# A change to a kernel

A Trainium2 kernel in raw Bass. Each change is traced through the code before it is run; then its result is given, and at the end why.

## The inputs

From the reference program:

~~~python
D_MODEL = 1024
BATCH = 1
SEQ = 512
DEPTH = 1
HEAD_DIM = 64
NSA_HEADS = D_MODEL // (2 * HEAD_DIM)
NSA_KV_GROUPS = max(1, NSA_HEADS // 4)
NSA_HPG = NSA_HEADS // NSA_KV_GROUPS
NSA_CMP_LEN = 32
NSA_CMP_STRIDE = 16
NSA_CMP_HID = 128
NSA_SEL_BLOCK = 64
NSA_SEL_TOP = 16
NSA_WINDOW = 512
NSA_Q_CHUNK = 64
MOBA_HEADS = D_MODEL // (2 * HEAD_DIM)
MOBA_BLOCK = 256
MOBA_TOP = 3
MOBA_Q_CHUNK = 32
N_EXPERTS = 32
TOP_K = 4
D_FF = 1024
SWIGLU_LIMIT = 7.0
SWIGLU_ALPHA = 1.702
MOE_BLOCK = 128
EPS = 1e-6
NEG = -1e30
FORCE_SCORE = 1e4
NSA_W = NSA_HEADS * HEAD_DIM
NSA_KV_W = NSA_KV_GROUPS * HEAD_DIM
MOBA_W = MOBA_HEADS * HEAD_DIM
MIX_W = NSA_W + MOBA_W
IN_WIDTHS = (NSA_W, NSA_KV_W, NSA_KV_W, NSA_KV_W, NSA_KV_W, NSA_KV_W, NSA_KV_W,
             3 * NSA_HEADS, MOBA_W, MOBA_W, MOBA_W)
IN_W = sum(IN_WIDTHS)
_gather_blocks = jax.vmap(jax.vmap(lambda blocks, idx: blocks[idx]))
MIX_WIDTH = D_MODEL
DA_HEADS = 4
DA_QK_DIM = 64
DA_V_DIM = 2 * DA_QK_DIM
def setup_inputs(seed=0):
    out = dict(first_inputs(seed))
    for name, value in second_inputs(seed + 1).items():
        if name != "x":
            out[name + "_2"] = value
    return out
def setup_inputs(seed=0):
    import zlib
    import numpy as np
    out = dict(_drawn_inputs(seed))
    spreads = {}
    factors = {'ada_b': 3.011,
     'ln1_g': 8.0,
     'ln2_g': 4.075,
     'nsa_q_gain': 8.0,
     'nsa_k_gain': 8.0,
     'nsa_cmp_pos': 3.671,
     'moba_q_gain': 8.0,
     'moba_k_gain': 8.0,
     'router_b': 4.09,
     'exp_b1': 8.0,
     'exp_b2': 8.0,
     'norm_w_2': 3.894,
     'q_norm_w_2': 8.0,
     'k_norm_w_2': 8.0,
     'lambda_q1_2': 8.0,
     'lambda_k1_2': 8.0,
     'lambda_q2_2': 5.86,
     'lambda_k2_2': 4.655,
     'subln_w_2': 8.0}
    for name, (base, spread) in spreads.items():
        noise = np.random.default_rng([zlib.crc32(name.encode()), seed]).standard_normal(out[name].shape)
        drawn = base * np.exp(spread * noise) if base else spread * noise
        out[name] = jnp.asarray(drawn.astype(out[name].dtype))
    for name, factor in factors.items():
        out[name] = (out[name] * factor).astype(out[name].dtype)
    return out
~~~

## The kernel

This version passes the check below. Parts that the changes do not touch are left out, as marked.

~~~python
from contextlib import ExitStack
import concourse.bass as bass
from concourse import mybir
F32 = mybir.dt.float32
I32 = mybir.dt.int32
U32 = mybir.dt.uint32
ALU = mybir.AluOpType
ACT = mybir.ActivationFunctionType
X = mybir.AxisListType.X
P = 128
S = 512
D = 1024
# ... lines 13 to 18 left out
CMP_N = 32
CMP_L, CMP_STRIDE = 32, 16
NEXP, TOPK, FF = 32, 4, 1024
CAP = 128
# ... lines 23 to 40 left out
    at, before = FIRST_SLOT, {}
    for name, part, n in plan:
        before[name, part] = at
# ... lines 44 to 46 left out
    after = [("w_in_2", i, 1) for i in range(14)] + [("w_out_2", i, 1) for i in range(4)]
    at = moe + SLOTS * NEXP
    for name, part, n in after:
        before[name, part] = at
# ... lines 51 to 53 left out
    quads = [4] + [4, 2, 3] * 3 + [3, 2, 3] * 7 + [2]
# ... lines 55 to 61 left out
def two_block_layer(nc, x, vec_rows_in, misc_in, ada_w, w_in, nsa_cmp_pos, nsa_cmp_w1, nsa_cmp_w2, w_out, router_w,
                    exp_w1, exp_b1, exp_w2, exp_b2, w_in_2, w_out_2, out):
    PLAN, AFTER, PLACE, MOE0 = chunk_plan()
    QUADS, RANK_AT = expert_places()
    ROWS_BY = [QUAD * sum(QUADS[:n]) for n in range(NEXP + 1)]
    PARTS_BY = [sum(QUADS[:n]) for n in range(NEXP + 1)]
    h2_dram = nc.dram_tensor("h2_rows", (S, D), F32, kind="Internal").ap()
    y_dram = nc.dram_tensor("expert_sums", (JUNK + CAP, D), F32, kind="Internal").ap()
    with ExitStack() as ctx:
# ... lines 71 to 74 left out
        bank = [ctx.enter_context(nc.psum_tensor(f"bank{i}", [P, 512], F32)) for i in range(8)]
        ring = sb("ring", [P, SLOTS, 8, SW])
        ringf = ring[:, :, :, :].rearrange("p s k c -> p (s k c)")
        resT = sb("resT", [P, ND, S])
# ... lines 79 to 85 left out
        mod = sb("mod", [P, 48])
# ... lines 87 to 136 left out
        xgT = [room(1024 + D * n, [ND, CAP]) for n in range(2)]
# ... lines 138 to 140 left out
        route = room(4608, [NT, NEXP, 4])
# ... lines 142 to 166 left out
        meta = sb("meta", [P, 4])
# ... lines 168 to 219 left out
        xt_t, xt_ok = sem("xt_t"), sem("xt_ok")
# ... lines 221 to 232 left out
        class BlockSignals:
            def __init__(self, n):
                self.hot, self.idx, self.meta, self.src, self.got, self.xt, self.xt_ok = (
                    sem(n + w) for w in ("hot", "idx", "meta", "src", "got", "xt", "xt_ok"))
                self.u, self.u_in, self.g, self.sig, self.act, self.at, self.at_ok = (
                    sem(n + w) for w in ("u", "u_in", "g", "sig", "act", "at", "at_ok"))
                self.rows, self.dst, self.y, self.y_ok, self.put, self.free = (
                    sem(n + w) for w in ("rows", "dst", "y", "y_ok", "put", "free"))
        main, over = BlockSignals("m_"), BlockSignals("o_")
# ... lines 242 to 250 left out
        b2_t, b2_ok = sem("b2_t"), sem("b2_ok")
# ... lines 252 to 277 left out
        def t_job(name, part, col, dst, g=None, scale=None):
            return dict(kind="T", name=name, part=part, col=col, dst=dst,
                        how="norm" if g is not None else "plain", g=g, scale=scale)
        def v_job(name, part, col, width, i0, dst, how="plain"):
            return dict(kind="V", name=name, part=part, col=col, width=width, i0=i0, dst=dst, how=how,
# ... lines 283 to 285 left out
        nsa_jobs += [dict(kind="G", how="sigmoid", dst=nsa_gate[:, :, :], name=None, g=None, scale=None)]
# ... lines 287 to 406 left out
        def act_project(act, link, jobs, after={}):
# ... lines 408 to 424 left out
        def dve_project(dve, link, jobs, after={}):
            for j in jobs:
                if j["how"] == "plain":
                    dve.wait_ge(z_done, j["at"] + 1)
                    if j["scale"] is not None:
                        ins = dve.tensor_scalar(j["dst"], job_z(j), j["scale"], None, ALU.mult)
                    else:
                        ins = dve.tensor_copy(j["dst"], job_z(j))
                else:
                    dve.wait_ge(z_r, j["r_at"] + 1)
                    if j["how"] == "norm":
                        g = gain[:, j["g"]:j["g"] + 1]
                        refine_root_of(dve, link, job_r(j), mean_bank(j)[:, :], 1.0, sq[j["norm_at"] % 2])
                        ins = dve.scalar_tensor_tensor(out=j["dst"], in0=job_z(j), scalar=g, in1=job_r(j),
                                                       op0=ALU.mult, op1=ALU.mult)
                    elif j["how"] == "silu":
                        ins = dve.tensor_tensor(j["dst"], job_z(j), job_r(j), ALU.mult)
                    else:
                        ins = dve.tensor_copy(j["dst"], job_r(j))
# ... lines 444 to 447 left out
        for br in range(2):
            for h in [0, 4, 1, 5, 2, 6, 3, 7]:
                half = HD * (h // 4)
                for i in range(NT):
                    nsa_steps.append(dict(
# ... lines 453 to 455 left out
                        over=nsa_gate[:, i, 3 * h + br + 1:3 * h + br + 2], dst=omix[:, i, HD * h:HD * h + HD], add=True))
        for h in range(HEADS):
            half = HD * (h % 2)
            for i in range(NT):
                moba_steps.append(dict(
# ... lines 461 to 463 left out
                    over=None, dst=omix[:, i, 512 + HD * h:512 + HD * h + HD], add=False))
        for h in range(4):
            for i in range(NT):
                da_steps.append(dict(
# ... lines 468 to 470 left out
                    bias=bias4[:, h, 384 - P * i:384 - P * i + S], dst=omix[:, i, P * h:P * h + P]))
# ... lines 472 to 554 left out
        def dve_attend(dve, link, steps, beside=False):
            def accumulate(st):
# ... lines 557 to 565 left out
                if st["add"]:
                    ins = dve.scalar_tensor_tensor(out=st["dst"], in0=bank[6 + n % 2][:, st["v0"]:st["v0"] + st["vw"]], scalar=c,
                                                   in1=st["dst"], op0=ALU.mult, op1=ALU.add)
                else:
                    ins = dve.tensor_scalar(st["dst"], bank[6 + n % 2][:, st["v0"]:st["v0"] + st["vw"]], c, None, ALU.mult)
# ... lines 571 to 634 left out
        def dve_da(dve, link):
# ... lines 636 to 645 left out
            def take(st):
                dve.wait_ge(o_done, st["at"] + 1)
                dve.tensor_copy(st["dst"], bank[6 + st["at"] % 2][:, 0:P]).then_inc(o_acc, 1)
# ... lines 649 to 662 left out
        def act_norm(act, link, r):
            for t in range(ND):
# ... lines 665 to 669 left out
                act.activation(sq[t % 2], resT[:, t, :], ACT.Square).then_inc(sq_ok, 1)
# ... lines 671 to 677 left out
        def dve_norm(dve, link, r, scale, done):
            dve.wait_ge(rstd_ok, r + 1)
            refine_root_of(dve, link, rr[0], bank[0][:, :], 1.0 / D, sq[0])
            for t in range(ND):
                dve.scalar_tensor_tensor(out=hT[:, t, :], in0=resT[:, t, :], scalar=scale[:, t:t + 1], in1=rr[0],
# ... lines 683 to 710 left out
        def result_rows(pe, t):
# ... lines 712 to 714 left out
            for i in range(NT):
                mm = pe.transpose(bank[5 + t % 2][:, P * i:P * i + P], resT[:, t, i * P:(i + 1) * P], ident[:, :])
# ... lines 717 to 721 left out
        def dve_out(dve, r, scale, res0):
            for n in range(ND):
                dve.wait_ge(out_t, ND * r + n + 1)
                if scale is None:
                    ins = dve.tensor_tensor(resT[:, n, :], bank[2 + n % 3][:, :], resT[:, n, :], ALU.add)
                else:
                    ins = dve.scalar_tensor_tensor(out=resT[:, n, :], in0=bank[2 + n % 3][:, :],
                                                   scalar=scale[:, n:n + 1], in1=resT[:, n, :], op0=ALU.mult, op1=ALU.add)
                ins.then_inc(res_ok, 1)
        B2_AT = range(10, 10 + ND)
        assert QUADS[-1] == 2
# ... lines 733 to 735 left out
        def _(sp):
            def rows(ap):
                return ap.rearrange("(k p) n -> p k n", p=P)
            def load(name, part, n, m):
# ... lines 740 to 754 left out
                dst = ring[:, slot(n), :, :]
                if name == "ada":
                    sp.dma_start(dst, rows(ada_w[0])[:, :, SW * part:SW * (part + 1)]).then_inc(landed[slot(n)], 16)
                elif name == "q_nsa":
                    for t in range(2):
                        for g in range(2):
                            c0 = HD * (2 * part + t + 4 * g)
                            sp.dma_start(dst[:, :, P * t + HD * g:P * t + HD * (g + 1)], rows(w_in[0])[:, :, c0:c0 + HD])\
                              .then_inc(landed[slot(n)] if (t, g) == (1, 1) else q_in, 16)
                elif name == "cmp_w1":
                    sp.dma_start(dst.rearrange("p k c -> p (k c)").rearrange("p (m h) -> p m h", h=P),
                                 nsa_cmp_w1[0, part].rearrange("(m q) h -> q m h", q=P)).then_inc(landed[slot(n)], 16)
                else:
# ... lines 768 to 771 left out
                    sp.dma_start(dst, rows(src[0])[:, :, c0:c0 + SW]).then_inc(landed[slot(n)], 16)
# ... lines 773 to 827 left out
        def _(pool):
# ... lines 829 to 858 left out
            for kv in range(2):
                pool.wait_ge(xt_ok, ND)
# ... lines 861 to 880 left out
            for n in range(NEXP):
                link(pool.memset(rank_at[:, n:n + 1], float(RANK_AT[n])))
                link(pool.memset(rows_at[:, n:n + 1], float(QUAD * QUADS[n])))
# ... lines 884 to 901 left out
            def put(sg, n, before, dst, quads):
                pool.wait_ge(sg.dst, n)
                for g in range(quads):
                    pool.wait_ge(sg.y_ok, before + (g + 1))
                    pool.sem_inc(waited_pool, 1)
                    pool.indirect_dma_start(y_quarters, bass.IndirectOffsetOnAxis(dst[:, g:g + 1], 0), ybuf[:, g, :],
# ... lines 908 to 914 left out
            fetch(main, 1, QUADS[0])
            pool.wait_ge(main.xt, 2)
            fetch(main, 2, QUADS[1])
            for n in range(NEXP + 1):
                if n + 2 < NEXP:
                    pool.wait_ge(main.xt, 2 * (n + 2))
                    fetch(main, n + 3, QUADS[n + 2])
                if 1 <= n < NEXP:
                    put(main, n, PARTS_BY[n - 1], dst_r[(n - 1) % 4], QUADS[n - 1])
# ... lines 924 to 937 left out
        def _(act):
# ... lines 939 to 952 left out
            for t in range(ND):
                act.wait_ge(xt_t, t + 1)
                act.activation(resT[:, t, :], bank[t % 4][:, :], ACT.Copy).then_inc(xt_ok, 1)
            act.dma_start(gate_w[:, :, :], w_in[0].rearrange("(k p) n -> p k n", p=P)[:, :, 1280:1304]).then_inc(gate_in, 16)
            act.wait_ge(consts, 10)
            act.wait_ge(xt_ok, ND)
# ... lines 959 to 961 left out
            act_shift(act, 0, mod[:, 0:8])
# ... lines 963 to 988 left out
            act_shift(act, 1, mod[:, 24:32])
# ... lines 990 to 1000 left out
            def rows_in(sg, n, to, quads):
                rows = QUAD * quads
                for a in range(2):
                    act.wait_ge(sg.xt, n + (a + 1))
                    act.activation(to[:, 4 * a:4 * a + 4, 0:rows],
                                   bank[6 + a][:, 0:4 * rows].rearrange("p (k q) -> p k q", k=4), ACT.Copy)\
                       .then_inc(sg.xt_ok, 1)
# ... lines 1008 to 1010 left out
            def hidden_in(sg, n, quads):
                for j in range(2):
                    act.wait_ge(sg.at, n + (j + 1))
                    act.activation(actT[:, j, 0:quads, :], bank[6 + j][:, 0:P * quads].rearrange("p (g t) -> p g t", t=P),
                                   ACT.Copy).then_inc(sg.at_ok, 1)
            def rows_done(sg, n, gate, quads):
                act.wait_ge(sg.dst, n)
                act.wait_ge(sg.y, n)
                for g in range(quads):
                    act.activation(ybuf[:, g, :], bank[4 + g // 2][:, SW * (g % 2):SW * (g % 2 + 1)], ACT.Copy,
                                   scale=gate[:, g, 2:3]).then_inc(sg.y_ok, 1)
            rows_in(main, 0, xgT[0], QUADS[0])
            for n in range(NEXP + 1):
                if n >= 1:
                    hidden_in(main, 2 * (n - 1), QUADS[n - 1])
                if n + 1 < NEXP:
                    rows_in(main, 2 * (n + 1), xgT[(n + 1) % 2], QUADS[n + 1])
                if n < NEXP:
                    gates_of(main, n + 1, QUADS[n])
                if n >= 1:
                    if n < NEXP:
                        if n >= 2:
                            act.wait_ge(main.free, n - 1)
                        rows_done(main, n, meta_r[(n - 1) % 4], QUADS[n - 1])
            act.wait_ge(main.dst, NEXP)
            act.wait_ge(main.y, NEXP)
            for g in range(QUADS[-1]):
# ... lines 1038 to 1042 left out
            with act.If(extra > 0):
                with act.Fori(0, extra) as o:
                    rows_in(over, o * 2, xgT[0], 4)
# ... lines 1046 to 1085 left out
        def _(pe):
# ... lines 1087 to 1114 left out
            for t in range(ND):
                if t >= 4:
                    pe.wait_ge(xt_ok, t - 3)
# ... lines 1118 to 1121 left out
            pe.wait_ge(xt_ok, ND)
# ... lines 1123 to 1140 left out
                    mm = pe.matmul(bank[6][:, P + HD * g:P + HD * g + HD], hid4[:, g, :, :].rearrange("p r n -> p (r n)"),
                                   cw2[:, 1, :], start=True, stop=True)
                mm.then_inc(c_pe, 1)
            def keys_turned():
                pe.wait_ge(c_dv, C_KN)
                pe.transpose(bank[5][:, 0:CMP_N], kc_n[:, :], ident[0:CMP_N, 0:CMP_N]).then_inc(c_pe, 1)
            def cmp_scores():
                pe.wait_ge(c_dv, C_KT)
                for g in range(2):
                    for n in range(4 * NT):
                        i, hh = n // 4, n % 4
                        mm = pe.matmul(bank[5 + g][:, CMP_N * n:CMP_N * (n + 1)],
                                       qkT[HD * g:HD * g + HD, hh, i * P:(i + 1) * P], kcT[HD * g:HD * g + HD, :],
                                       start=True, stop=True)
                    mm.then_inc(c_pe, 1)
            pe_project(pe, nsa_jobs, 0, {5: hidden_layer, 6: keys_values, 7: keys_turned, 8: cmp_scores})
            pe.wait_ge(z_free, nsa_jobs[-1]["at"] + 1)
            for g in range(2):
                pe.wait_ge(c_dv, C_P + g)
                for i in range(NT):
                    n = 4 * (NT * g + i)
                    mm = pe.transpose(bank[5 + g][:, P * i:P * i + P], cmp_s[:, n:n + 4, :].rearrange("p h n -> p (h n)"),
                                      ident[:, :])
                mm.then_inc(c_pe, 1)
            for g in range(2):
                pe.wait_ge(c_ac, 5 + g)
                for i in range(NT):
                    mm = pe.matmul(bank[CMP_BANK[i]][:, SW * g:SW * g + SW], cmp_pT[:, g, P * i:P * i + P],
                                   vc_diag[:, g, :], start=True, stop=True)
                    if g == 1:
                        mm.then_inc(c_pe, 1)
            pe_attend(pe, nsa_steps, lambda: pe.wait_ge(c_dv, C_O))
            pe.wait_ge(t_ok, O_NSA)
            pe.wait_ge(o_acc, O_NSA)
            pe_project(pe, moba_jobs,
                       after={moba_jobs[n]["at"]: lambda parts=parts: modulate(parts) for n, parts in MOD_AFTER.items()})
            pe.wait_ge(z_free, moba_jobs[-1]["at"] + 1)
            pe_attend(pe, moba_steps)
            pe.wait_ge(o_acc, O_MOBA)
            pe_out(pe, 0, "w_out", 0)
            pe_norm(pe, 1, [ND - 2, ND - 1])
            pe.wait_ge(rt_in, 16)
            for k in range(ND):
                pe.wait_ge(h_ok, ND + k + 1)
                mm = pe.matmul(bank[6][0:NEXP, :], rw[:, k, :], hT[:, k, :], start=(k == 0), stop=(k == ND - 1))
            mm.then_inc(r_pe, 1)
            pe.wait_ge(lgT_ok, 1)
            for i in range(NT):
                mm = pe.transpose(bank[7][:, NEXP * i:NEXP * (i + 1)], lgT[:, i * P:(i + 1) * P], ident[0:NEXP, 0:NEXP])
            mm.then_inc(r_pe, 1)
            for i in range(NT):
                for a in range(2):
                    if i >= 1:
                        pe.wait_ge(h2_ok, 2 * (i - 1) + a + 1)
                    for k in range(4):
                        mm = pe.transpose(bank[4 + a][:, P * k:P * k + P], hT[:, 4 * a + k, i * P:(i + 1) * P], ident[:, :])
                    mm.then_inc(h2_t, 1)
            pe.wait_ge(sel_ok, 1)
            for i in range(NT):
                for j in range(i + 1):
                    mm = pe.matmul(bank[7][:, NEXP * i:NEXP * (i + 1)], (before_tok if j == i else ones)[:, :],
                                   sel[:, j, :], start=(j == 0), stop=(j == i))
            for j in range(NT):
                mm = pe.matmul(bank[7][0:NEXP, NEXP * NT:NEXP * (NT + 1)], ones[:, 0:NEXP], sel[:, j, :],
                               start=(j == 0), stop=(j == NT - 1))
            for j in range(NT):
                mm = pe.matmul(bank[6][0:NEXP, 0:1], sel[:, j, :], ones[:, 0:1], start=(j == 0), stop=(j == NT - 1))
            mm.then_inc(r_pe, 1)
            def indices(sg, n, route_at, quads):
                rows = QUAD * quads
                pe.wait_ge(sg.hot, n)
                for i in range(NT):
                    mm = pe.matmul(bank[4][0:rows, 0:4], onehot[:, i, 0:rows], route_at[:, i, :], start=(i == 0),
                                   stop=(i == NT - 1))
                mm.then_inc(sg.idx, 1)
            def spread(sg, n, quads):
                rows = QUAD * quads
                pe.wait_ge(sg.meta, n)
                for g in range(quads):
# ... lines 1220 to 1240 stand in the diff
                    for g in range(quads):
                        for c in range(4):
                            mm = pe.matmul(bank[g][QUAD * c:QUAD * (c + 1), :].rearrange("p (h n) -> p h n", h=2),
                                           rowsT[:, k, QUAD * g:QUAD * (g + 1)], w[:, :, SW * c:SW * (c + 1)],
# ... lines 1245 to 1250 stand in the diff
                for q in range(4):
                    wait_slot(8 + q)
                    for j in range(2):
                        w = ring[:, 8 + q, 4 * j:4 * j + 4, :]
                        for g in range(quads):
                            for c in range(4):
                                mm = pe.matmul(bank[4 + g // 2][QUAD * c:QUAD * (c + 1), SW * (g % 2):SW * (g % 2 + 1)],
                                               actT[:, j, g, QUAD * q:QUAD * (q + 1)], w[:, c, :],
                                               start=(q == 0 and j == 0 and g % 2 == 0),
                                               stop=(q == 3 and j == 1 and (g % 2 == 1 or g == quads - 1)),
                                               skip_group_check=True)
                    if used and q < 3:
                        mm.then_inc(w2_used, 1)
                mm.then_inc(sg.y, 1)
            FILLS = [fill_of(MOE0 + s) for s in range(SLOTS)]
            pe.wait_ge(h2_ok, 2 * NT)
            indices(main, 1, route[:, :, 0, :], QUADS[0])
            pe.wait_ge(sel_ok, 2)
            for i in range(NT):
                pe.transpose(bank[2][0:NEXP, i * P:(i + 1) * P], gates[:, i, :], ident[:, :])
            for i in range(NT):
                mm = pe.transpose(bank[3][0:NEXP, i * P:(i + 1) * P], posm[:, i, :], ident[:, :])
            mm.then_inc(r_pe, 1)
            pe.wait_ge(gT_ok, 1)
            pe.wait_ge(turned_ok, 1)
            pe.wait_ge(perm_ok, 1)
            for i in range(NT):
                pe.matmul(bank[5][:, NEXP * i:NEXP * (i + 1)], gatesT[:, i * P:(i + 1) * P], perm[:, :], start=True,
                          stop=True)
            for i in range(NT):
                pe.matmul(bank[5][:, P + NEXP * i:P + NEXP * (i + 1)], posmT[:, i * P:(i + 1) * P], perm[:, :],
                          start=True, stop=True)
            pe.matmul(bank[5][:, 2 * P:2 * P + NEXP], ones[0:NEXP, :], perm_id[:, :], start=True, stop=True)
            pe.matmul(bank[5][:, 2 * P + NEXP:2 * P + 2 * NEXP], ones[0:NEXP, :], perm_n[:, :], start=True, stop=True)              .then_inc(r_pe, 1)
            turn_rows(main, 16, QUADS[0])
            pe.wait_ge(repl_ok, 1)
            spread(main, 1, QUADS[0])
            indices(main, 2, route[:, :, 1, :], QUADS[1])
# ... lines 1289 to 1324 stand in the diff
                    if n + 2 < NEXP:
                        pe.wait_ge(main.meta, n + 3)
                    pe.wait_ge(main.at_ok, 2 * n)
                    second_layer(main, QUADS[n - 1], wait_slot, True)
            pe.wait_ge(main.u_in, NEXP)
            pe.wait_ge(main.at_ok, 2 * NEXP)
            pe.wait_ge(hot_last_ok, 1)
            pe.wait_ge(y_last_ok, QUADS[-1])
            for j in range(2):
                for g in range(QUADS[-1]):
                    for c in range(4):
                        rows = slice(QUAD * c, QUAD * (c + 1))
                        mm = pe.matmul(bank[2 * c + j][:, :], y_last[rows, g, P * j:P * (j + 1)], hot_last[rows, g, :],
                                       start=(g == 0), stop=(g == QUADS[-1] - 1))
                mm.then_inc(last_t, 1)
            pe.wait_ge(last_ok, ND)
            pe.wait_ge(r_dv, 1)
            extra = pe.value_load(extra_i[0:1, 0:1], min_val=0, max_val=31)
            with pe.If(extra > 0):
                with pe.Fori(0, extra) as o:
                    indices(over, o + 1, route_o, 4)
                    spread(over, o + 1, 4)
                    turn_rows(over, o * 16 + 16, 4)
                    pe.wait_ge(over.xt_ok, o * 2 + 2)
                    pe.wait_ge(over_in, o * (16 * SLOTS) + 16 * SLOTS)
                    first_layer(over, xgT[0], 4, lambda s: None, False)
                    turn_hidden(over, o + 1, 4)
                    pe.wait_ge(over.at_ok, o * 2 + 2)
                    pe.wait_ge(over.dst, o + 1)
                    second_layer(over, 4, lambda s: None, False)
                    pe.wait_ge(over.y_ok, o * 4 + 4)
            pe.matmul(bank[2][:, 510:512], ident[:, :], ident[:, 0:2], start=True, stop=True).then_inc(over_done, 1)
            for i in range(NT):
                pe.wait_ge(y_in[i], 16)
                for t in range(ND):
                    mm = pe.transpose(bank[t][:, i * P:(i + 1) * P], y_rows[i][:, P * t:P * (t + 1)], ident[:, :])
                mm.then_inc(y_used, 1)
            pe.wait_ge(res_ok, ND + 1)
            pe_norm(pe, 2)
            pe_project(pe, da_jobs, 2 * ND)
            pe.wait_ge(z_free, da_jobs[-1]["at"] + 1)
            pe_da(pe)
            pe.wait_ge(o_acc, O_DA)
            pe_project(pe, ret_jobs)
            pe.wait_ge(z_free, ret_jobs[-1]["at"] + 1)
            def ret_values(h):
                for i in range(NT):
                    for kt in range(NT):
                        if i == 0:
                            pe.wait_ge(rt_d, 4 * h + kt + 1)
                        if kt == 0 and h >= 1:
                            pe.wait_ge(rt_rd, 4 * (h - 1) + i + 1)
                        mm = pe.matmul(bank[4 + i][:, 0:P], ret_s[h % 2][:, kt, i * P:(i + 1) * P],
                                       vtok[:, kt, P * h:P * (h + 1)], start=(kt == 0), stop=(kt == NT - 1))
                    mm.then_inc(rt_pv, 1)
            for h in range(4):
                half = HD * (h % 2)
                for kt in range(NT):
                    if h >= 1:
                        pe.wait_ge(rt_d, 4 * (h - 1) + kt + 1)
                    pe.matmul(bank[kt][:, :], qkT[half:half + HD, 2 + h // 2, kt * P:(kt + 1) * P],
                              qkT[half:half + HD, h // 2, :], start=True, stop=True).then_inc(rt_s, 1)
                if h >= 1:
                    ret_values(h - 1)
            ret_values(3)
            pe.wait_ge(rt_m, 4)
            pe_out(pe, 1, "w_out_2", 2 * ND)
            for t in (ND - 2, ND - 1):
                result_rows(pe, t)
        @block.vector
        def _(dve):
            count = [0]
            def link(ins):
                count[0] += 1
                ins.then_inc(dv, 1)
                dve.wait_ge(dv, count[0])
            def bc(ap, shape):
                return ap.to_broadcast(shape)
            dve.wait_ge(vec_t, 1)
            g2 = bank[0][:, 80:86].rearrange("p (a b) -> p a b", b=2)
# ... lines 1405 to 1420 left out
            link(dve.tensor_tensor(mod[:, 0:16], bank[5][:, 0:16], vecs[:, 0:16], ALU.add))
            dve.scalar_tensor_tensor(out=a1, in0=mod[:, 8:16], scalar=1.0, in1=vecs[:, 48:56],
# ... lines 1423 to 1425 left out
            def lay_out():
                dve.wait_ge(turned, 4 * 16)
                for kv in range(2):
                    for r in range(2):
                        for g in range(2):
# ... lines 1431 to 1433 left out
                            dst = cmp_in[kv][lanes, :, CMP_N * g:CMP_N * g + CMP_N - 1]
                            dve.tensor_copy(dst[:, 0:8, :], z[:, :, 0:CMP_N - 1])
                            dve.tensor_copy(dst[:, 8:16, :], z[:, :, 1:CMP_N])
# ... lines 1437 to 1518 left out
            link(dve.tensor_tensor(mod[:, 16:48], bank[5][:, 16:48], vecs[:, 16:48], ALU.add))
            dve.scalar_tensor_tensor(out=a2, in0=mod[:, 32:40], scalar=1.0, in1=vecs[:, 56:64],
# ... lines 1521 to 1523 left out
            dve_out(dve, 0, mod[:, 16:24], 0)
# ... lines 1525 to 1562 left out
            dve.tensor_scalar(route[:, :, :, 0], tb, -float(S), None, ALU.add)
            dve.tensor_copy(route[:, :, :, 1], tb)
            dve.tensor_copy(route[:, :, 0:1, 2], gates[:, :, 0:1])
            link(dve.memset(route[:, :, :, 3], 1.0))
            dve.wait_ge(r_pe, 3)
            link(dve.scalar_tensor_tensor(out=posm, in0=bank[7][:, 0:NT * NEXP].rearrange("p (i e) -> p i e", e=NEXP),
                                          scalar=1.0, in1=sel, op0=ALU.add, op1=ALU.mult))
            dve.tensor_scalar(posm, posm, -1.0, None, ALU.add).then_inc(pos_ok, 1)
            dve.wait_ge(pos_ok, 1)
            def settle(sg, ins):
                if sg is main:
                    link(ins)
                else:
                    dve.drain()
            def who(sg, base, at, rows):
                dve.tensor_tensor(onehot[:, :, 0:rows], bc(base.unsqueeze(1), [P, NT, rows]), bc(at, [P, NT, rows]),
                                  ALU.is_equal).then_inc(sg.hot, 1)
            def who_at(n):
                rows = QUAD * QUADS[n]
                who(main, iota_c[:, 0:rows], posp[:, :, n:n + 1], rows)
            def sources(sg, n, rows):
                dve.wait_ge(sg.idx, n)
                dve.tensor_copy(meta[0:rows, :], bank[4][0:rows, 0:4]).then_inc(sg.meta, 1)
                dve.wait_ge(sg.meta, n)
                if sg is main and n >= 2:
                    dve.wait_ge(main.got, 16 * (n - 1))
                dve.tensor_scalar(src_i[0:rows, :], meta[0:rows, 0:1], float(S), None, ALU.add).then_inc(sg.src, 1)
            def targets(sg, n, to, dst, quads):
                dve.wait_ge(sg.rows, n)
                settle(sg, dve.tensor_copy(to[:, 0:quads, :], bank[4][:, 16:16 + 4 * quads].rearrange("p (g c) -> p g c", c=4)))
                settle(sg, dve.tensor_tensor(dst_f[:, 0:quads], to[:, 0:quads, 3], slot_row[:, 0:quads], ALU.mult))
                settle(sg, dve.scalar_tensor_tensor(out=dst_f[:, 0:quads], in0=to[:, 0:quads, 1], scalar=4.0,
                                                    in1=dst_f[:, 0:quads], op0=ALU.mult, op1=ALU.subtract))
                dve.tensor_tensor(dst[:, 0:quads], dst_f[:, 0:quads], slot_base[:, 0:quads], ALU.add).then_inc(sg.dst, 1)
            def biases(sg, e):
                settle(sg, dve.tensor_copy(b1_one.unsqueeze(2), b1T[:, :, bass.ds(e, 1)]))
                settle(sg, dve.transpose(b1_rows.rearrange("p (k q) -> p k q", q=QUAD),
                                         bc(b1_one.unsqueeze(2), [P, 16, QUAD])))
            def swiglu(sg, n, quads):
                for g in range(quads):
                    ins = dve.tensor_tensor(u_in[:, g, :], bank[g][:, :], b1_rows, ALU.add)
                ins.then_inc(sg.u_in, 1)
                dve.wait_ge(sg.u_in, n)
                dve.tensor_scalar(g_t[:, 0:quads, :], u_in[:, 0:quads, 0:SW], LIMIT, None, ALU.min).then_inc(sg.g, 1)
                settle(sg, dve.tensor_scalar(l_t[:, 0:quads, :], u_in[:, 0:quads, SW:2 * SW], LIMIT, -LIMIT, ALU.min, ALU.max))
                dve.wait_ge(sg.g, n)
                settle(sg, dve.scalar_tensor_tensor(out=l_t[:, 0:quads, :], in0=l_t[:, 0:quads, :], scalar=1.0,
                                                    in1=g_t[:, 0:quads, :], op0=ALU.add, op1=ALU.mult))
                dve.wait_ge(sg.sig, n)
                if sg is main and n >= 2:
                    dve.wait_ge(main.at, 2 * (n - 1))
                dve.tensor_tensor(act_t[:, 0:quads, :], l_t[:, 0:quads, :], s_t[:, 0:quads, :], ALU.mult)\
                   .then_inc(sg.act, 1)
            who(main, iota_c[:, 0:QUAD * QUADS[0]], posm[:, :, 0:1], QUAD * QUADS[0])
            dve.tensor_copy(cnt_col[:, :], bank[6][0:NEXP, 0:1])
            dve.scalar_tensor_tensor(out=key_row[:, :], in0=bank[7][0:NEXP, NEXP * NT:NEXP * (NT + 1)], scalar=float(NEXP),
                                     in1=tie_row[:, :], op0=ALU.mult, op1=ALU.add)
            link(dve.scalar_tensor_tensor(out=key_col[:, :], in0=bank[6][0:NEXP, 0:1], scalar=float(NEXP),
                                          in1=tie_col[:, :], op0=ALU.mult, op1=ALU.add))
            link(dve.tensor_scalar(key_row[:, :], key_row[:, :], key_col[:, 0:1], None, ALU.is_gt))
            link(dve.tensor_reduce(rank_col[:, :], key_row[:, :], X, ALU.add))
            link(dve.tensor_scalar(perm[:, :], rank_at[:, :], rank_col[:, 0:1], None, ALU.is_equal))
            dve.tensor_scalar(perm_id[:, :], perm[:, :], tok_id[0:NEXP, 0:1], None, ALU.mult)
            dve.tensor_scalar(perm_n[:, :], perm[:, :], cnt_col[:, 0:1], None, ALU.mult).then_inc(perm_ok, 1)
            sources(main, 1, QUAD * QUADS[0])
            dve.wait_ge(r_pe, 4)
            dve.tensor_copy(gatesT, bank[2][0:NEXP, :]).then_inc(gT_ok, 1)
            dve.wait_ge(r_pe, 5)
            dve.tensor_copy(order_i[0:1, :], bank[5][0:1, 2 * P:2 * P + NEXP]).then_inc(order_ok, 1)
            link(dve.tensor_copy(posp[:, :, :], bank[5][:, P:2 * P].rearrange("p (i e) -> p i e", e=NEXP)))
            dve.tensor_copy(route[:, :, 1:NEXP, 2],
                            bank[5][:, 0:P].rearrange("p (i e) -> p i e", e=NEXP)[:, :, 1:NEXP])
            who_at(1)
            dve.tensor_copy(order_f[:, :], bank[5][:, 2 * P:2 * P + NEXP])
            link(dve.tensor_tensor(cnt[:, 0, :], bank[5][:, 2 * P + NEXP:2 * P + 2 * NEXP], rows_at[:, :], ALU.subtract))
            link(dve.tensor_scalar(cnt[:, 1, :], cnt[:, 0, :], 0.0, None, ALU.is_gt))
            for m in range(1, 4):
                link(dve.scalar_tensor_tensor(out=cnt[:, 1, :], in0=cnt[:, 0, :], scalar=float(CAP * m), in1=cnt[:, 1, :],
                                              op0=ALU.is_gt, op1=ALU.add))
            link(dve.tensor_tensor_scan(cnt[:, 2, :], ones[:, 0:NEXP], cnt[:, 1, :], 0.0, ALU.mult, ALU.add))
            dve.memset(o_cell[:, 0:1], 0.0)
            dve.tensor_copy(extra_i[0:1, 0:1], cnt[0:1, 2, NEXP - 1:NEXP]).then_inc(r_dv, 1)
            dve.wait_ge(main.idx, 2)
            targets(main, 1, meta_r[0], dst_r[0], QUADS[0])
            sources(main, 2, QUAD * QUADS[1])
            who_at(2)
# ... lines 1649 to 1659 stand in the diff
                    e = dve.value_load(order_i[0:1, n:n + 1], min_val=0, max_val=NEXP - 1)
                biases(main, e)
                if n + 2 < NEXP:
                    dve.wait_ge(main.idx, n + 3)
                if n + 1 < NEXP:
                    targets(main, n + 2, meta_r[(n + 1) % 4], dst_r[(n + 1) % 4], QUADS[n + 1])
                if n + 2 < NEXP:
# ... lines 1667 to 1672 stand in the diff
            for g in range(QUADS[-1]):
                for i in range(NT):
                    ins = dve.tensor_scalar(hot_last[:, g, P * i:P * (i + 1)], iota_c[:, :], float(P * i), to_last[:, g, 1:2],
                                            ALU.add, ALU.is_equal)
            ins.then_inc(hot_last_ok, 1)
            dve.wait_ge(b2_ok, ND)
            for j in range(2):
                dve.wait_ge(last_t, j + 1)
                for t in range(j, ND, 2):
                    dve.scalar_tensor_tensor(out=resT[:, t, :], in0=bank[t][:, :], scalar=mod[:, 40 + t:41 + t],
                                             in1=resT[:, t, :], op0=ALU.mult, op1=ALU.add).then_inc(last_ok, 1)
            dve.wait_ge(last_ok, ND)
            dve.wait_ge(main.free, NEXP - 1)
            extra = dve.value_load(extra_i[0:1, 0:1], min_val=0, max_val=31)
            with dve.If(extra > 0):
                with dve.Fori(0, extra) as o:
                    dve.wait_ge(over.free, o + 1)
                    dve.tensor_scalar(cnt[:, 3, :], cnt[:, 2, :], o_cell[:, 0:1], None, ALU.is_le)
                    dve.drain()
                    dve.tensor_reduce(o_cell[:, 1:2], cnt[:, 3, :], X, ALU.add)
                    dve.tensor_tensor(cnt[:, 3, :], cnt[:, 3, :], cnt[:, 1, :], ALU.mult)
                    dve.drain()
                    dve.tensor_reduce(o_cell[:, 2:3], cnt[:, 3, :], X, ALU.add)
                    dve.drain()
                    dve.tensor_tensor(o_cell[:, 3:4], o_cell[:, 0:1], o_cell[:, 2:3], ALU.subtract)
                    dve.drain()
                    dve.tensor_scalar(o_cell[:, 3:4], o_cell[:, 3:4], float(CAP), None, ALU.mult)
                    dve.tensor_scalar(cnt[:, 3, :], iota_c[:, 0:NEXP], o_cell[:, 1:2], None, ALU.is_equal)
                    dve.drain()
                    dve.tensor_tensor(cnt[:, 0, :], cnt[:, 3, :], rows_at[:, :], ALU.mult)
                    dve.tensor_tensor(cnt[:, 3, :], cnt[:, 3, :], order_f[:, :], ALU.mult)
                    dve.drain()
                    dve.tensor_reduce(o_cell[:, 2:3], cnt[:, 0, :], X, ALU.add)
                    dve.tensor_reduce(order_c[:, :], cnt[:, 3, :], X, ALU.add)
                    dve.drain()
                    dve.tensor_tensor(o_cell[:, 3:4], o_cell[:, 3:4], o_cell[:, 2:3], ALU.add)
                    dve.tensor_copy(pos_i[0:1, 0:1], o_cell[0:1, 1:2])
                    dve.tensor_copy(exp_i[0:1, 0:1], order_c[0:1, :])
                    dve.drain()
                    dve.tensor_scalar(iota_b[:, :], iota_c[:, :], o_cell[:, 3:4], None, ALU.add)
                    dve.tensor_scalar(o_cell[:, 0:1], o_cell[:, 0:1], 1.0, None, ALU.add).then_inc(exp_ok, 1)
                    dve.wait_ge(exp_ok, o + 1)
                    dve.sem_inc(waited_dve, 1)
                    at = dve.value_load(pos_i[0:1, 0:1], min_val=0, max_val=NEXP - 1)
                    of = dve.value_load(exp_i[0:1, 0:1], min_val=0, max_val=NEXP - 1)
                    biases(over, of)
                    dve.tensor_copy(route_o[:, :, :], route[:, :, bass.ds(at, 1), :].rearrange("p i e c -> p i (e c)"))
                    dve.drain()
                    for i in range(NT):
                        ins = dve.tensor_scalar(onehot[:, i, :], iota_b[:, :], posp[:, i, bass.ds(at, 1)], None,
                                                ALU.is_equal)
                    ins.then_inc(over.hot, 1)
                    sources(over, o + 1, CAP)
                    targets(over, o + 1, meta_r[0], dst_r[0], 4)
                    dve.wait_ge(over_in, o * (16 * SLOTS) + 16 * SLOTS)
                    dve.wait_ge(over.u, o + 1)
                    swiglu(over, o + 1, 4)
            dve.wait_ge(y_used, NT)
            for t in range(ND):
                dve.scalar_tensor_tensor(out=resT[:, t, :], in0=bank[t][:, :], scalar=mod[:, 40 + t:41 + t],
                                         in1=resT[:, t, :], op0=ALU.mult, op1=ALU.add).then_inc(res_ok, 1)
            dve.wait_ge(lam_in, 16)
            for m in range(2):
                dve.tensor_tensor_reduce(out=lam_rows[:, 2 * m, :], in0=lam_rows[:, 2 * m, :], in1=lam_rows[:, 2 * m + 1, :],
                                         scale=1.0, scalar=0.0, op0=ALU.mult, op1=ALU.add, accum_out=lam[:, m:m + 1])
            dve.tensor_scalar(subln, subln, 1.0 - LAMBDA_INIT, None, ALU.mult)
            link(dve.tensor_copy(lgam[:, 0, :], ret_decays))
            link(dve.tensor_scalar(lgam[:, 1, :], lgam[:, 0, :], -1.0, None, ALU.mult))
            dve.tensor_tensor(lgam[:, 1, :], lgam[:, 0, :], lgam[:, 1, :], ALU.max).then_inc(g_dv, 1)
            dve.wait_ge(g_ac, 2)
            link(dve.tensor_scalar(lam[:, 4:5], lam[:, 2:3], lam[:, 3:4], LAMBDA_INIT, ALU.subtract, ALU.add))
            dve.tensor_scalar(lam[:, 5:6], lam[:, 4:5], -1.0, None, ALU.mult)
            link(dve.tensor_scalar(lgam[:, 3, :], lgam[:, 2, :], 1.0, None, ALU.add))
            dve.tensor_scalar(lgam[:, 5, :], lgam[:, 3, :], 1.0, None, ALU.is_equal)
            link(dve.tensor_scalar(lgam[:, 3, :], lgam[:, 3, :], -1.0, 1e-30, ALU.add, ALU.max))
            link(dve.reciprocal(lgam[:, 3, :], lgam[:, 3, :]))
            link(dve.tensor_tensor(lgam[:, 3, :], lgam[:, 2, :], lgam[:, 3, :], ALU.mult))
            link(dve.tensor_tensor(lgam[:, 3, :], lgam[:, 3, :], lgam[:, 4, :], ALU.mult))
            link(dve.tensor_tensor(lgam[:, 5, :], lgam[:, 5, :], lgam[:, 2, :], ALU.mult))
# ... lines 1752 to 1834 left out
~~~

## The check

Each version is built for the chip and then run in the instruction-level simulator with its race detector on. The run must end, and the outputs must be finite and agree with the reference within bounds. A version can fail by a data race, a semaphore race, a deadlock, NaN or inf, wrong values, a read of memory that it has not written, or a refusal by the build. The simulator fills memory that was never written with NaN and refuses most reads of bytes that still belong to an earlier tile.

## Change 1, to the kernel above

~~~diff
--- before.py
+++ after.py
@@ -1220,21 +1220,21 @@
                     mm = pe.matmul(bank[4][:, 16 + 4 * g:20 + 4 * g], repl[0:rows, g, :], meta[0:rows, :], start=True,
                                    stop=True)
                 mm.then_inc(sg.rows, 1)
-            def turn_rows(sg, n, quads):
+            def turn_rows(sg, n, quads, halves=range(2)):
                 rows = QUAD * quads
                 pe.wait_ge(sg.got, n)
-                for a in range(2):
+                for a in halves:
                     for k in range(4):
                         mm = pe.transpose(bank[6 + a][:, rows * k:rows * (k + 1)],
                                           xg[0:rows, P * (4 * a + k):P * (4 * a + k + 1)], ident[0:rows, 0:rows])
                     mm.then_inc(sg.xt, 1)
-            def turn_hidden(sg, n, quads):
+            def turn_hidden(sg, n, quads, halves=range(2)):
                 pe.wait_ge(sg.act, n)
-                for j in range(2):
+                for j in halves:
                     for g in range(quads):
                         mm = pe.transpose(bank[6 + j][:, P * g:P * (g + 1)], act_t[:, g, :].rearrange("p (n j) -> p j n", j=2)[:, j, :], ident[:, :])
                     mm.then_inc(sg.at, 1)
-            def first_layer(sg, rowsT, quads, wait_slot, used):
+            def first_layer(sg, rowsT, quads, wait_slot, used, between=lambda k: None):
                 for k in range(ND):
                     wait_slot(k)
                     w = ring[:, k, :, :].rearrange("p a b -> p (a b)").rearrange("p (h n) -> p h n", h=2)
@@ -1245,6 +1245,7 @@
                                            start=(k == 0), stop=(k == ND - 1))
                     if used:
                         mm.then_inc(w1_used, 1)
+                    between(k)
                 if not used:
                     mm.then_inc(sg.u, 1)
             def second_layer(sg, quads, wait_slot, used):
@@ -1289,36 +1290,41 @@
             for n in range(NEXP + 1):
                 def wait_slot(s):
                     pe.wait_ge(landed[s], 16 * ((n if s < 8 else n - 1) + FILLS[s]))
+                def between(k):
+                    if k == 2 and n - 1 in B2_AT:
+                        pe.wait_ge(b2_ok, n - B2_AT[0])
+                    if n >= 2 and k in (1, 2):
+                        turn_hidden(main, n, QUADS[n - 1], [k - 1])
+                    if k == 3:
+                        if n >= 2:
+                            pe.wait_ge(main.y_ok, PARTS_BY[n - 1])
+                        if n + 1 < NEXP:
+                            if n == 0:
+                                pe.wait_ge(main.dst, 1)
+                                pe.wait_ge(main.meta, 2)
+                            spread(main, n + 2, QUADS[n + 1])
+                    if k == 4 and n + 2 < NEXP:
+                        indices(main, n + 3, route[:, :, n + 2, :], QUADS[n + 2])
+                    if k in (5, 6) and n + 1 < NEXP:
+                        if n >= 2:
+                            pe.wait_ge(main.at_ok, 2 * n)
+                        turn_rows(main, 16 * (n + 2), QUADS[n + 1], [k - 5])
                 if n < NEXP:
                     pe.wait_ge(main.xt_ok, 2 * (n + 1))
-                if n >= 2:
-                    turn_hidden(main, n, QUADS[n - 1])
-                if n < NEXP:
                     if n >= 1:
                         pe.wait_ge(main.u_in, n)
-                    first_layer(main, xgT[n % 2], QUADS[n], wait_slot, True)
+                    first_layer(main, xgT[n % 2], QUADS[n], wait_slot, True, between)
+                else:
+                    turn_hidden(main, n, QUADS[n - 1])
+                    pe.wait_ge(main.y_ok, PARTS_BY[n - 1])
                 if n == 1:
+                    pe.wait_ge(main.xt_ok, 2 * (n + 2))
                     turn_hidden(main, 1, QUADS[0])
-                if n >= 2:
-                    pe.wait_ge(main.y_ok, PARTS_BY[n - 1])
                 if n in B2_AT:
                     t = n - B2_AT[0]
-                    pe.wait_ge(main.at_ok, 2 * n)
+                    pe.wait_ge(main.xt_ok, 2 * (n + 2))
                     pe.matmul(bank[7][:, :], b2_keep[:, P * t:P * (t + 1)], gatesT, start=True, stop=True)\
                       .then_inc(b2_t, 1)
-                if n + 1 < NEXP:
-                    if n == 0:
-                        pe.wait_ge(main.dst, 1)
-                        pe.wait_ge(main.meta, 2)
-                    spread(main, n + 2, QUADS[n + 1])
-                if n + 2 < NEXP:
-                    indices(main, n + 3, route[:, :, n + 2, :], QUADS[n + 2])
-                if n + 1 < NEXP:
-                    if n >= 1:
-                        pe.wait_ge(main.at_ok, 2 * n)
-                    if n in B2_AT:
-                        pe.wait_ge(b2_ok, n - B2_AT[0] + 1)
-                    turn_rows(main, 16 * (n + 2), QUADS[n + 1])
                 if n >= 1:
                     if n + 1 < NEXP:
                         pe.wait_ge(main.dst, n + 2)
@@ -1649,11 +1655,6 @@
             dve.wait_ge(b1_in, 64)
             link(dve.transpose(b1T.rearrange("p k e -> p (k e)"), b1_rows))
             for n in range(NEXP):
-                if n in B2_AT:
-                    t = n - B2_AT[0]
-                    dve.wait_ge(b2_t, t + 1)
-                    dve.scalar_tensor_tensor(out=resT[:, t, :], in0=bank[7][:, :], scalar=mod[:, 40 + t:41 + t],
-                                             in1=resT[:, t, :], op0=ALU.mult, op1=ALU.add).then_inc(b2_ok, 1)
                 if n == 0:
                     e = 0
                 else:
@@ -1667,6 +1668,11 @@
                     sources(main, n + 3, QUAD * QUADS[n + 2])
                 if n + 3 < NEXP:
                     who_at(n + 3)
+                if n in B2_AT:
+                    t = n - B2_AT[0]
+                    dve.wait_ge(b2_t, t + 1)
+                    dve.scalar_tensor_tensor(out=resT[:, t, :], in0=bank[7][:, :], scalar=mod[:, 40 + t:41 + t],
+                                             in1=resT[:, t, :], op0=ALU.mult, op1=ALU.add).then_inc(b2_ok, 1)
                 dve.wait_ge(w1_used, 8 * (n + 1))
                 swiglu(main, n + 1, QUADS[n])
             to_last = meta_r[(NEXP - 1) % 4]
~~~

### Trace

**1. The diff, hunk by hunk.**
- `turn_rows` and `turn_hidden` gain `halves`, a list that picks bank 6 (half 0) or bank 7 (half 1); each half still increments `sg.xt` or `sg.at` once.
- `first_layer` gains `between(k)`, called after each k of ND=8, after the `w1_used` increment.
- The PE expert loop moves `turn_hidden` to k=1,2, the `y_ok` wait and `spread` to k=3, `indices` to k=4, and `turn_rows` to k=5,6. The n=32 trip keeps its own `turn_hidden` and `y_ok` wait.
- After the first layer, the n=1 trip gains `pe.wait_ge(main.xt_ok, 2 * (n + 2))` before `turn_hidden(main, 1, QUADS[0])`. The b2 matmul into bank 7 waits on `xt_ok` instead of `at_ok`.
- DVE: the b2 accumulate into `resT` moves from the head of the trip to after `who_at(n + 3)`, before the `w1_used` wait.
- ACT and Pool are not changed.

**2. Helpers.** With the default `range(2)`, `turn_rows` and `turn_hidden` behave as before, so the overflow calls and the pre-loop `turn_rows(main, 16, QUADS[0])` keep their counts. `between` defaults to a function that does nothing, so `first_layer(over, ...)` is unaffected. `between` is defined inside the loop and called in the same trip, so it sees the current n.

**3. Trip n=0.** PE waits `xt_ok` 2, which ACT's pre-loop `rows_in(main, 0, xgT[0], QUADS[0])` supplies. There is no `u_in` wait.
- At k=3, `dst` 1 and `meta` 2 are awaited. DVE gives them before its loop in `targets(main, 1, ...)` and `sources(main, 2, ...)`, whose own waits (`rows` 1, `idx` 2) are met by the pre-loop `spread` and `indices`.
- `spread` for 2 then writes bank 4 columns 16 and up, after the `dst` 1 that follows DVE's read of them.
- At k=4, `indices` for 3 needs `hot` 3. The increments run: `who` gives 1, `who_at(1)` gives 2, `who_at(2)` gives 3, all before DVE's loop.
- At k=5,6, `turn_rows(main, 32, QUADS[1])` needs `got` 32 and fills banks 6 and 7. Their previous reader finished with `xt_ok` 2.
- `main.xt` becomes 4. No second layer runs, since n=0.

**4. ACT beside it.** ACT's trip 0 skips `hidden_in`, runs `rows_in(main, 2, xgT[1], QUADS[1])` against `xt` 3 and 4, and leaves `xt_ok` at 4. It then runs `gates_of(main, 1, ...)`, whose body is among the left-out lines. DVE's `swiglu` for expert 0 follows `w1_used` 8. ACT then enters trip 1, where the first statement is `hidden_in(main, 2 * (n - 1), QUADS[n - 1])`, that is `hidden_in(main, 0, ...)`, with `act.wait_ge(sg.at, n + (j + 1))`: it waits for `at` 1.

**5. Trip n=1 on PE.** `xt_ok` 4 is met, and `u_in` 1 comes from DVE's trip 0. In `between`, k=1,2 does nothing, since `turn_hidden` asks `n >= 2`.
- At k=3 there is no `y_ok` wait. `spread` for 3 waits `meta` 3, and `sources(main, 3, ...)` in DVE's trip 0 comes after `targets(main, 2, ...)`, whose read of bank 4 is settled by `link`. That orders the overwrite.
- At k=4, `indices` for 4 uses `hot` 4, from `who_at(3)`.
- At k=5,6, `turn_rows(main, 48, QUADS[2])` has no `at_ok` wait, and banks 6 and 7 were freed by `xt_ok` 4. `main.xt` becomes 6, and `main.at` is still 0.

**6. The new wait at n=1.** After the first layer PE reaches `pe.wait_ge(main.xt_ok, 2 * (n + 2))`, which is 6. Its purpose is plain: banks 6 and 7 now hold expert 2's turned rows, and `turn_hidden(main, 1, QUADS[0])` would overwrite them. Who brings `xt_ok` from 4 to 6? The only printed increment of `main.xt_ok` is in `rows_in`, and expert 2's call is `rows_in(main, 4, xgT[0], QUADS[2])` in ACT's trip 1. In that trip the code reads

`if n >= 1: hidden_in(main, 2 * (n - 1), QUADS[n - 1])`
`if n + 1 < NEXP: rows_in(main, 2 * (n + 1), ...)`

so ACT must first pass `at` 1. That increment comes from `turn_hidden(main, 1, QUADS[0])`, which stands after PE's wait. PE waits for `xt_ok` 6 from ACT, and ACT waits for `at` 1 from PE.

**7. Can anything else break the cycle?** `main.at` is incremented only in `turn_hidden`; no call with `main` precedes this one, because the `between` call is guarded by `n >= 2`. The overflow calls use the separate `over` semaphores. ACT's queue is strict FIFO by the Trainium skill's PSUM page, and a wait in front of the activation holds its sequencer, so `rows_in` cannot be taken early. The old order had `turn_hidden(main, 1, ...)` before `turn_rows` for expert 2, with `at_ok` 2 between them, matching ACT's order. The change reverses the PE side only. No timing avoids this.

**8. Later trips, briefly.** For n≥2, `turn_hidden` stands at k=1,2, ahead of `turn_rows` at k=5,6 with `at_ok` 2n between, which agrees with ACT's order. At n=10, `xt_ok` 24 is reachable, since `at` 20 has been posted by then. `b2_ok` at k=2 of n=11 is 1, given by DVE's trip 10; at n=18 it is 8, from trip 17, so bank 7 is handed over in order. `y_ok` `PARTS_BY[n - 1]` covers expert n-2, whose second layer ran in trip n-1. At n=32, `turn_hidden` follows `xt_ok` 64, awaited in trip 31. Bank 4 stays guarded by `dst` n+2 and `meta` n+3 before `second_layer`.

**9. DVE's moved block.** At n=10, DVE waits `b2_t` 1 after `who_at(13)`. PE posts it after the first layer, whose `between` needs of DVE only what it gave in trip 9. So this place alone would not stall.

**10. Weighing.** One fault is found and it is met on every schedule: the n=1 trip on PE stands at `xt_ok` 6 while ACT stands at `at` 1. Pool, DVE and the DMA queues then run dry behind them. No earlier race or illegal operand was found in trips 0 and 1. The forecast is a run that never ends, with the simulator stopping on a deadlock.

Verdict before the run: it deadlocks (chance of passing: 3 in 100).

### Result

The version deadlocked.

~~~text
DeadlockException: Deadlock detected!
simulate(): machine quiescent with 10 timeline(s) still parked — deadlock:
  Core 0: ACT waits for PE, PE waits for ACT.
  The program has branches, so an instruction said to be still to come may never run.
  Core 0: ACT is stuck at I-4705 (Activation, kernel.py:1014): m_at (Sem181) is 0 and must be >= 1. PE I-7880 (Matmult, kernel.py:1235) would add 1, but comes 4 instructions after I-7876, where PE is stuck; 63 more instructions would add to it.
  Core 0: PE is stuck at I-7876 (EventSemaphore, just before kernel.py:1235): m_xt_ok (Sem175) is 4 and must be >= 6. ACT I-4709 (Activation, kernel.py:1005) would add 1, but comes 2 instructions after I-4705, where ACT is stuck; 59 more instructions would add to it.
  Core 0: PL is stuck at I-3076 (EventSemaphore, just before kernel.py:907): m_y_ok (Sem186) is 0 and must be >= 1. ACT I-4716 (Activation, kernel.py:1020) would add 1, but comes 6 instructions after I-4705, where ACT is stuck; 86 more instructions would add to it.
  Core 0: DVE is stuck at I-18070 (EventSemaphore, just before kernel.py:1620): m_sig (Sem179) is 1 and must be >= 2. ACT I-4713 (Activation, kernel.py:1010) would
~~~

## Trying a fix

Step 6 found it: PE waits for m_xt_ok 6 (it is 4) before turn_hidden(main, 1, QUADS[0]), while ACT waits for m_at 1 (it is 0) before rows_in. The repair must restore ACT's order, hidden before rows, with at_ok 2 between.

~~~diff
--- before.py
+++ after.py
@@ -1294,5 +1294,5 @@
                     if k == 2 and n - 1 in B2_AT:
                         pe.wait_ge(b2_ok, n - B2_AT[0])
-                    if n >= 2 and k in (1, 2):
+                    if n >= 1 and k in (1, 2):
                         turn_hidden(main, n, QUADS[n - 1], [k - 1])
                     if k == 3:
@@ -1307,5 +1307,5 @@
                         indices(main, n + 3, route[:, :, n + 2, :], QUADS[n + 2])
                     if k in (5, 6) and n + 1 < NEXP:
-                        if n >= 2:
+                        if n >= 1:
                             pe.wait_ge(main.at_ok, 2 * n)
                         turn_rows(main, 16 * (n + 2), QUADS[n + 1], [k - 5])
@@ -1318,7 +1318,4 @@
                     turn_hidden(main, n, QUADS[n - 1])
                     pe.wait_ge(main.y_ok, PARTS_BY[n - 1])
-                if n == 1:
-                    pe.wait_ge(main.xt_ok, 2 * (n + 2))
-                    turn_hidden(main, 1, QUADS[0])
                 if n in B2_AT:
                     t = n - B2_AT[0]
~~~

Trip 1 now follows later trips: turn_hidden posts at 1 and 2, at_ok 2 frees banks 6 and 7, then turn_rows refills them. The xt_ok 4 wait covers the earlier rows. The new risk is waiting for act 1 inside the first layer; DVE's trip 0 gives it after w1_used 8, and the left-out gates_of likely needs only that trip's g. Counts stay whole, so a pass is likely unless a later fault was hidden. Chance of passing: 88 in 100.

The patched version passed the check.

The pass confirms that PE and ACT now agree in trip 1, and the later trips pass with it; the patched version was not run on a chip. The patch cures the fault and keeps the whole interleaving. It gives up the freedom to run trip 1's matmuls from k=2 on before `act` 1. Another place would be after the first layer: `turn_hidden`, `at_ok` 2, then `turn_rows`. What the forecast says of `gates_of` is a guess at left-out lines.

## Why change 1 failed

The rule comes from the code: a wait must not stand before the instruction that its own increment depends on. Before the change, the n=1 `turn_hidden` came before `turn_rows`, with an `at_ok` wait between them, and that protected these lines. A chip would hang too (not run). The debugging page of the Trainium skill names unsatisfiable semaphore waits as a usual cause of hangs.

The trace in hindsight. The forecast was right, and by the true cause. Step 6 decided it, and step 7 closed the ways out.

Step 4 noted that the body of `gates_of` is left out; the verdict did not rest on it. The failing run settles trips 0 and 1 up to the stall. Steps 8 and 9, on later trips, were first tested by the patched version, whose pass agrees with them.

To carry over. When work that two engines hand to each other under semaphores, here through shared PSUM banks, is reordered on one engine, write out the other engine's order of waits for the first trips as well, especially the trip that the guards treat specially, and check that each awaited increment is not behind the wait itself.
